# Sample-row output projection in the mix stage: stacked high and low operands, split by column half, with a new residual addition

A Trainium2 kernel in raw Bass, reviewed for correctness before it was run.

## The reference

~~~python
import jax, jax.numpy as jnp
from jax import lax
import numpy as np
D_MODEL = 1024
BATCH = 1
SEQ = 2048
DEPTH = 1
DEC_BATCH = 8
DEC_SEQ = 1
PAST_LEN = 4096
PAGE_SIZE = 128
HEAD_DIM = 64
CONV_WIDTH = D_MODEL // 4
CONV_K = 3
FOX_WIDTH = D_MODEL // 2
FOX_HEADS = FOX_WIDTH // HEAD_DIM
MEM_WIDTH = D_MODEL // 4
MEM_HEADS = MEM_WIDTH // HEAD_DIM
MEM_LEN = 256
MIX_WIDTH = CONV_WIDTH + FOX_WIDTH + MEM_WIDTH
D_FF = -(-8 * D_MODEL // (3 * 256)) * 256
Q_BLOCK = 128
EPS = 1e-6
IN_SIZES = (CONV_WIDTH, CONV_WIDTH, CONV_WIDTH, FOX_WIDTH, FOX_WIDTH, FOX_WIDTH, FOX_HEADS, MEM_WIDTH)
IN_WIDTH = sum(IN_SIZES)
kernel_name = "hymba_conv_fox_memory_decode_step"
def _normalize(x):
    xf = x.astype(jnp.float32)
    return xf * lax.rsqrt(jnp.mean(xf * xf, axis=-1, keepdims=True) + EPS)
def rmsnorm(x, g):
    return (_normalize(x) * g.astype(jnp.float32)).astype(x.dtype)
def split_proj(h, w_in, b_f):
    p = h @ w_in
    offs = [int(o) for o in np.cumsum(IN_SIZES)[:-1]]
    b_c, c_c, h_c, q, k, v, f_logit, q_m = jnp.split(p, offs, axis=-1)
    B, T = h.shape[0], h.shape[1]
    q = q.reshape(B, T, FOX_HEADS, HEAD_DIM)
    k = k.reshape(B, T, FOX_HEADS, HEAD_DIM)
    v = v.reshape(B, T, FOX_HEADS, HEAD_DIM)
    q_m = q_m.reshape(B, T, MEM_HEADS, HEAD_DIM)
    logf = jax.nn.log_sigmoid((f_logit + b_f).astype(jnp.float32))
    return b_c, c_c, h_c, q, k, v, logf, q_m
def causal_conv(buf, conv_w, n_out):
    out = conv_w[0] * buf[:, 0:n_out]
    for i in range(1, CONV_K):
        out = out + conv_w[i] * buf[:, i:i + n_out]
    return out
def fox_prompt(q, k, v, logf):
    B, S, H, Dh = q.shape
    scale = Dh ** -0.5
    c = jnp.cumsum(logf, axis=1)
    ck = jnp.transpose(c, (0, 2, 1))
    n_blk = S // Q_BLOCK
    qb = q.reshape(B, n_blk, Q_BLOCK, H, Dh).transpose(1, 0, 2, 3, 4)
    cqb = ck.reshape(B, H, n_blk, Q_BLOCK).transpose(2, 0, 1, 3)
    kpos = jnp.arange(S)
    def block(args):
        qi, cqi, bi = args
        s = jnp.einsum('bqhd,bkhd->bhqk', qi, k).astype(jnp.float32) * scale
        s = s + cqi[..., :, None] - ck[:, :, None, :]
        qpos = bi * Q_BLOCK + jnp.arange(Q_BLOCK)
        mask = kpos[None, :] <= qpos[:, None]
        p = jax.nn.softmax(jnp.where(mask, s, -jnp.inf), axis=-1)
        return jnp.einsum('bhqk,bkhd->bqhd', p.astype(v.dtype), v)
    o = lax.map(block, (qb, cqb, jnp.arange(n_blk)))
    return o.transpose(1, 0, 2, 3, 4).reshape(B, S, H * Dh)
def fox_sample(q, k_new, v_new, logf_new, k_past, v_past, logf_past):
    B, T, H, Dh = q.shape
    P = k_past.shape[1]
    scale = Dh ** -0.5
    k_all = jnp.concatenate([k_past.astype(k_new.dtype), k_new], axis=1)
    v_all = jnp.concatenate([v_past.astype(v_new.dtype), v_new], axis=1)
    lf_all = jnp.concatenate([logf_past.astype(jnp.float32), logf_new], axis=1)
    c = jnp.transpose(jnp.cumsum(lf_all, axis=1), (0, 2, 1))
    cq = c[:, :, P:]
    s = jnp.einsum('bqhd,bkhd->bhqk', q, k_all).astype(jnp.float32) * scale
    s = s + cq[..., :, None] - c[:, :, None, :]
    kpos = jnp.arange(P + T)
    qpos = P + jnp.arange(T)
    mask = kpos[None, :] <= qpos[:, None]
    p = jax.nn.softmax(jnp.where(mask, s, -jnp.inf), axis=-1)
    o = jnp.einsum('bhqk,bkhd->bqhd', p.astype(v_all.dtype), v_all)
    return o.reshape(B, T, H * Dh)
def mem_attention(q_m, mem_k, mem_v):
    B, T = q_m.shape[0], q_m.shape[1]
    s = jnp.einsum('bqhd,bmhd->bhqm', q_m, mem_k.astype(q_m.dtype)).astype(jnp.float32) * (HEAD_DIM ** -0.5)
    p = jax.nn.softmax(s, axis=-1)
    o = jnp.einsum('bhqm,bmhd->bqhd', p.astype(q_m.dtype), mem_v.astype(q_m.dtype))
    return o.reshape(B, T, MEM_WIDTH)
def mem_kv(mem, mem_norm_g, w_mem_kv):
    kv = rmsnorm(mem, mem_norm_g) @ w_mem_kv
    mk, mv = jnp.split(kv, [MEM_WIDTH], axis=-1)
    B = mem.shape[0]
    return mk.reshape(B, MEM_LEN, MEM_HEADS, HEAD_DIM), mv.reshape(B, MEM_LEN, MEM_HEADS, HEAD_DIM)
def mix_out(y_conv, y_fox, y_mem, out_norm_g, w_out):
    y = jnp.concatenate([_normalize(y_conv), _normalize(y_fox), _normalize(y_mem)], axis=-1)
    y = (y * out_norm_g.astype(jnp.float32)).astype(y_conv.dtype)
    return y @ w_out
def swiglu(h, w_gate, w_up, w_down):
    return (jax.nn.silu(h @ w_gate) * (h @ w_up)) @ w_down
def setup_inputs(seed: int = 0) -> dict:
    key = jax.random.key(seed)
    ks = jax.random.split(key, 24)
    n_pages = PAST_LEN // PAGE_SIZE
    n_pool = (DEC_BATCH * n_pages * 5) // 4
    f32 = jnp.float32
    nrm = lambda k, shape, s=1.0: jax.random.normal(k, shape, f32) * s
    page_table = jax.random.permutation(ks[0], n_pool)[:DEC_BATCH * n_pages].reshape(DEC_BATCH, n_pages).astype(jnp.int32)
    return {
        "x_prompt": nrm(ks[1], (BATCH, SEQ, D_MODEL)),
        "x_sample": nrm(ks[2], (DEC_BATCH, DEC_SEQ, D_MODEL)),
        "mem_prompt": nrm(ks[3], (BATCH, MEM_LEN, D_MODEL)),
        "cache_k": nrm(ks[4], (DEPTH, n_pool, PAGE_SIZE, FOX_HEADS, HEAD_DIM)),
        "cache_v": nrm(ks[5], (DEPTH, n_pool, PAGE_SIZE, FOX_HEADS, HEAD_DIM)),
        "cache_logf": jax.nn.log_sigmoid(2.0 + nrm(ks[6], (DEPTH, n_pool, PAGE_SIZE, FOX_HEADS), 1.0)),
        "state_conv": nrm(ks[7], (DEPTH, DEC_BATCH, CONV_K - 1, CONV_WIDTH)),
        "cache_mem_k": nrm(ks[8], (DEPTH, DEC_BATCH, MEM_LEN, MEM_HEADS, HEAD_DIM)),
        "cache_mem_v": nrm(ks[9], (DEPTH, DEC_BATCH, MEM_LEN, MEM_HEADS, HEAD_DIM)),
        "page_table": page_table,
        "norm1_g": 1.0 + nrm(ks[10], (DEPTH, D_MODEL), 0.1),
        "w_in": nrm(ks[11], (DEPTH, D_MODEL, IN_WIDTH), D_MODEL ** -0.5),
        "b_f": 2.0 + nrm(ks[12], (DEPTH, FOX_HEADS), 0.5),
        "conv_w": nrm(ks[13], (DEPTH, CONV_K, CONV_WIDTH), CONV_K ** -0.5),
        "mem_norm_g": 1.0 + nrm(ks[14], (DEPTH, D_MODEL), 0.1),
        "w_mem_kv": nrm(ks[15], (DEPTH, D_MODEL, 2 * MEM_WIDTH), D_MODEL ** -0.5),
        "out_norm_g": 1.0 + nrm(ks[16], (DEPTH, MIX_WIDTH), 0.1),
        "w_out": nrm(ks[17], (DEPTH, MIX_WIDTH, D_MODEL), MIX_WIDTH ** -0.5),
        "norm2_g": 1.0 + nrm(ks[18], (DEPTH, D_MODEL), 0.1),
        "w_gate": nrm(ks[19], (DEPTH, D_MODEL, D_FF), D_MODEL ** -0.5),
        "w_up": nrm(ks[20], (DEPTH, D_MODEL, D_FF), D_MODEL ** -0.5),
        "w_down": nrm(ks[21], (DEPTH, D_FF, D_MODEL), D_FF ** -0.5),
        "final_norm_g": 1.0 + nrm(ks[22], (D_MODEL,), 0.1),
    }
def reference(x_prompt, x_sample, mem_prompt, cache_k, cache_v, cache_logf, state_conv, cache_mem_k, cache_mem_v,
              page_table, norm1_g, w_in, b_f, conv_w, mem_norm_g, w_mem_kv, out_norm_g, w_out, norm2_g,
              w_gate, w_up, w_down, final_norm_g):
    xp, xs = x_prompt, x_sample
    n_past = page_table.shape[1] * cache_k.shape[2]
    nk_p, nv_p, nlf_p, nconv_p, nmk_p, nmv_p = [], [], [], [], [], []
    nk_s, nv_s, nlf_s, nconv_s = [], [], [], []
    for l in range(DEPTH):
        hp = rmsnorm(xp, norm1_g[l])
        b_c, c_c, h_c, q, k, v, logf, q_m = split_proj(hp, w_in[l], b_f[l])
        u = c_c * h_c
        buf = jnp.pad(u, ((0, 0), (CONV_K - 1, 0), (0, 0)))
        y_conv = b_c * causal_conv(buf, conv_w[l], xp.shape[1])
        y_fox = fox_prompt(q, k, v, logf)
        mk, mv = mem_kv(mem_prompt, mem_norm_g[l], w_mem_kv[l])
        y_mem = mem_attention(q_m, mk, mv)
        xp = xp + mix_out(y_conv, y_fox, y_mem, out_norm_g[l], w_out[l])
        xp = xp + swiglu(rmsnorm(xp, norm2_g[l]), w_gate[l], w_up[l], w_down[l])
        nk_p.append(k); nv_p.append(v); nlf_p.append(logf)
        nconv_p.append(buf[:, -(CONV_K - 1):]); nmk_p.append(mk); nmv_p.append(mv)
        hs = rmsnorm(xs, norm1_g[l])
        b_c, c_c, h_c, q, k, v, logf, q_m = split_proj(hs, w_in[l], b_f[l])
        u = c_c * h_c
        buf = jnp.concatenate([state_conv[l].astype(u.dtype), u], axis=1)
        y_conv = b_c * causal_conv(buf, conv_w[l], xs.shape[1])
        k_past = cache_k[l, page_table].reshape(xs.shape[0], n_past, FOX_HEADS, HEAD_DIM)
        v_past = cache_v[l, page_table].reshape(xs.shape[0], n_past, FOX_HEADS, HEAD_DIM)
        lf_past = cache_logf[l, page_table].reshape(xs.shape[0], n_past, FOX_HEADS)
        y_fox = fox_sample(q, k, v, logf, k_past, v_past, lf_past)
        y_mem = mem_attention(q_m, cache_mem_k[l], cache_mem_v[l])
        xs = xs + mix_out(y_conv, y_fox, y_mem, out_norm_g[l], w_out[l])
        xs = xs + swiglu(rmsnorm(xs, norm2_g[l]), w_gate[l], w_up[l], w_down[l])
        nk_s.append(k); nv_s.append(v); nlf_s.append(logf); nconv_s.append(buf[:, -(CONV_K - 1):])
    y_prompt = rmsnorm(xp, final_norm_g)
    y_sample = rmsnorm(xs, final_norm_g)
    return (y_prompt, y_sample,
            jnp.stack(nk_p), jnp.stack(nv_p), jnp.stack(nlf_p), jnp.stack(nconv_p),
            jnp.stack(nmk_p), jnp.stack(nmv_p),
            jnp.stack(nk_s), jnp.stack(nv_s), jnp.stack(nlf_s), jnp.stack(nconv_s))
_drawn_inputs = setup_inputs
def setup_inputs(seed=0):
    import zlib
    import numpy as np
    out = dict(_drawn_inputs(seed))
    spreads = {}
    factors = {}
    for name, (base, spread) in spreads.items():
        noise = np.random.default_rng([zlib.crc32(name.encode()), seed]).standard_normal(out[name].shape)
        drawn = base * np.exp(spread * noise) if base else spread * noise
        out[name] = __import__('jax').numpy.asarray(drawn.astype(out[name].dtype))
    for name, factor in factors.items():
        out[name] = (out[name] * factor).astype(out[name].dtype)
    return out
~~~

## The kernel before

This version passed the check below.

Parts that the change does not touch are left out, as marked.

~~~python
import itertools
from collections import namedtuple
from contextlib import ExitStack, contextmanager
import concourse.bass as bass
from concourse import mybir
F32 = mybir.dt.float32
F32R = mybir.dt.float32r
I32 = mybir.dt.int32
U32 = mybir.dt.uint32
ALU = mybir.AluOpType
ACT = mybir.ActivationFunctionType
AX = mybir.AxisListType
RMAX = bass.bass_isa.ReduceOp.max
RADD = bass.bass_isa.ReduceOp.add
ds = bass.ds
P = 128
D = 1024
SEQ = 2048
HD = 64
CW = 256
FW = 512
MW = 256
FH = FW // HD
MH = MW // HD
MEM = 256
DB = 8
PAGES = 32
D_FF = 2816
DT = D // P
NT = SEQ // P
QCH = 4
FT = D_FF // P
PAIRS = FT // 2
RAW = 2
RING = 3
SLOTS = 4
PGROUPS = PAGES // 4
EPS = 1e-6
SCALE = HD ** -0.5
CONVS = 4
NEG = -1.0e30
BIG = 3.0e38
BLK = 512
PAD = 2
QCOL = 3 * CW
KCOL = QCOL + FW
VCOL = KCOL + FW
FCOL = VCOL + FW
MCOL = FCOL
PW = MCOL + MW
# ... lines 51 to 53 left out
def stage(nc, names):
    with ExitStack() as ctx:
        sems = [ctx.enter_context(nc.semaphore(n)) for n in names.split()]
# ... lines 57 to 66 left out
SERIAL = [0]
def alloc(ctx, nc):
# ... lines 69 to 71 left out
    def sb(name, shape, dt=F32):
        return ctx.enter_context(nc.sbuf_tensor(own_name(name), shape, dt))
    def ps(name, shape, dt=F32):
        return ctx.enter_context(nc.psum_tensor(own_name(name), shape, dt))
# ... lines 76 to 115 left out
def project_all(nc, c, io, scratch, dec, shared, common, key_pages, last_page, first_head, y_first):
    W = 428
    NB = 6
    RAWS, SPLIT, XS, OUTS, KEYS = 3, 5, 5, 4, 4
    SPLIT_BEFORE, LOAD_BEFORE = 4, 6
    GATE0 = FCOL - (NB - 1) * W
    FIRST, SECOND = (1, 2, 3, 4, 0, 5), (5, 1, 2, 3, 4, 0)
    LOADED = FIRST + SECOND[1:]
    MEM_ITEMS = 8
    N_ITEMS = 4 * len(LOADED) + MEM_ITEMS
    MAIN = 2 * NB * 8
    STEPS = MAIN + MEM_ITEMS
    OPENING = 7
    SAMPLE, TILE0, MEM0 = 0, 1, 1 + NT
    UNITS = MEM0 + 2
    KEY_GROUPS = DB * PAGES // 4
    KEYS_FROM, KEYS_PACE = 15, 1.12
    MEM_AT = 40
    ENTRIES = [("page", g) for g in range(MEM_AT)] + [("mem", m) for m in range(2)] + [("page", g) for g in range(MEM_AT, KEY_GROUPS)]
    GATES_AT, OWN_AT, CUM_AT = 58, 76, 6
    NS, NM = DB * FH, DB * MH
# ... lines 137 to 166 left out
    MAIN_ROWS = count - 4
# ... lines 168 to 210 left out
    with ExitStack() as ctx:
# ... lines 212 to 249 left out
        PEAKS = NS + NM
# ... lines 251 to 818 left out
FIRST_AT = (0, 1, 3, 3, 5, 5, 6, 6, 7)
SECOND_AT = (0, 1, 2, 3, 4, 5, 7, 7)
THIRD_AT = (1, 1, 2, 3, 3, 4, 5, 7, 8, 8, 10, 14)
START_AT = (1, 2, 4, 4, 4, 4, 7, 8, 9, 9, 10, 10)
MEMORY_LEAD_AT = (1, 2, 2, 3, 4, 5, 6, 7, 11, 13)
MEMORY_AT = (0, 1, 1, 2, 3, 4, 4, 5, 6, 8)
# ... lines 825 to 852 left out
def attend(nc, c, a, io, scratch, dec, key_of, cache, last_page, y_first, first_root):
    LAG = 3
    BANKS = 3
    PARTS = 4
    PACE, SECOND_PAGES = 5.5, 21
# ... lines 858 to 870 left out
    SLOTS_ALL = slot + LAG + 4
# ... lines 872 to 927 left out
    AHEAD = PGROUPS * DB - 1
# ... lines 929 to 946 left out
    with ExitStack() as ctx:
# ... lines 948 to 954 left out
        with stage(nc, names) as (block, s):
# ... lines 956 to 1154 left out
            def _(pe):
# ... lines 1156 to 1193 left out
                def values(m):
# ... lines 1195 to 1202 left out
                    pe.matmul(ps_o[:, r0 * P:], v_st, a.p_hi[:, m % PARTS, r0 * P:], start=(u.j == 0), stop=False)
                    pe.matmul(ps_o[:, r0 * P:], v_st, a.p_lo[:, m % PARTS, r0 * P:], start=False, stop=is_last(u)).then_inc(s.pv, 1)
                for n in range(SLOTS_ALL):
                    m = unit_at(n)
                    if m is not None:
# ... lines 1208 to 1211 left out
                        for r in range(first_row(u), QCH):
                            turned = pe.transpose(out[:, r * P:(r + 1) * P], probs(u.head, QCH * u.ch + r, u.j * P, (u.j + 1) * P), c.ident[:])
                        turned.then_inc(s.turned, 1)
                    late = value_at(n - 1)
                    if late is not None and units[late].j == 0:
# ... lines 1217 to 1223 left out
                    if u:
# ... lines 1225 to 1227 left out
                        for r in range(QCH):
                            mm = pe.matmul(out[:, r * HD:(r + 1) * HD], a.o_t[:, k % 2, r * P:(r + 1) * P], c.fold[:], start=True, stop=True)
                        mm.then_inc(s.o_ready, 1)
                    for b in row_at(n):
                        pe.wait_ge(s.row_summed, b + 1)
# ... lines 1233 to 1238 left out
            def _(act):
# ... lines 1240 to 1242 left out
                def exps(piece):
# ... lines 1244 to 1246 left out
                    else:
                        act.wait_ge(s.made, mem_mins[piece])
                    for r, i in enumerate(piece.rows):
                        out = probs(piece.head, i, 0, (i + 1) * P if fox else MEM)
# ... lines 1251 to 1254 left out
                for n in range(SLOTS_ALL):
# ... lines 1256 to 1265 left out
                    if m is not None:
                        r0 = first_row(units[m])
                        act.wait_ge(s.turned, m + 1)
                        if m >= PARTS:
                            act.wait_ge(s.pv, m - PARTS + 1)
                        act.activation(a.p_hi[:, m % PARTS, r0 * P:], ps_t[:, bank_of["unit", m], r0 * P:], ACT.Copy).then_inc(s.t_hi, 1)
                    for item in items_at(n):
                        if isinstance(item, Turn):
# ... lines 1274 to 1288 left out
                            else:
                                act.activation(a.q_hi[:, item.j * BLK:(item.j + 1) * BLK], src, ACT.Copy, scale=-SCALE).then_inc(s.in_hi, 1)
                        elif isinstance(item, SplitV):
                            nk = NT if is_fox(item.head) else MEM // P
# ... lines 1293 to 1324 left out
            def _(dve):
                waited = set()
                def lows(piece):
                    p, parity = piece_index[piece], piece.head % 2
                    before = phase_of[piece]
                    if before and before not in waited:
                        waited.add(before)
                        dve.wait_ge(s.turned, before)
                    dve.wait_ge(s.scored, p + 1)
                    if not is_fox(piece.head):
                        i = piece.rows[0]
                        dve.tensor_reduce(a.low[:, parity, i:i + QCH], ps_s[:, p % 2, :].rearrange("p (r k) -> p r k", r=QCH), AX.X,
                                          ALU.min).then_inc(s.made, 1)
                        return
                    i, = piece.rows
# ... lines 1340 to 1346 left out
                    dve.tensor_tensor_reduce(probs(piece.head, i, piece.p0, piece.p1), ps_s[:, p % 2, 0:piece.p1 - piece.p0],
                                             a.neg_cum[:, piece.p0:piece.p1], -1.0, start, ALU.add, ALU.min, low).then_inc(s.min, 1)
                dve.memset(a.q_lo[HD:P, :].bitcast(F32), 0.0).then_inc(s.low_zeroed, 1)
                for n in range(SLOTS_ALL):
# ... lines 1351 to 1388 left out
                        dve.wait_ge(s.o_ready, k + 1)
                        if u.head:
                            dve.wait_ge(stored[u.ch], 16 * u.head)
                        dve.tensor_tensor(a.o_out[:, u.ch, :, :], ps_t[:, bank_of["fold", k], 0:QCH * HD].rearrange("p (r d) -> p r d", d=HD),
                                          a.inv[:, part].unsqueeze(2).to_broadcast([P, QCH, HD]), ALU.mult).then_inc(s.o_out, 1)
def combine(nc, c, io, scratch, dec, first, y_first, first_root, stock, lead):
    N = NT + 1
    SAMP = NT
    RAWS = 4
    NS, NM = DB * FH, DB * MH
    ROUNDS = DB // 2
    FIRST = 6
    IN_RESIDUAL = (4, 5)
    groups = [(0, CW), (CW, FW), (CW + FW, MW)]
    def rows_of(k):
        return DB if k == SAMP else P
    def y_landed(k):
        return sum(48 if j < CONVS else 32 for j in range(1, k + 1) if j % 3 == k % 3)
    def weight_landed(d):
        return 16 * (d // RAWS)
    def turned_columns(k):
        if k == SAMP:
            return [(COLUMNS[-1] + half * WIDTHS[-1] + PROMPT[-1], half * SHARE, (half + 1) * SHARE) for half in range(2)]
        split = min(max(STARTS[-1] + PROMPT[-1] - k * P, 0), P)
        return [(k * P + t0 + shift, t0, t1) for shift, t0, t1 in ((0, 0, split), (SHARE, split, P)) if t0 < t1]
    def turned_stores(k):
        return 16 * sum(len(turned_columns(j)) for j in range(k % 2, k + 1, 2))
    with ExitStack() as ctx:
        sb, psum = alloc(ctx, nc)
        xn, gain_t = sb("x_normed", [P, D]), c.gain_t
        ss_x, rstd_x = sb("x_sum_squares", [P, N]), sb("x_rstd", [P, N])
        w_hi, w_lo = sb("wo_hi", [P, DT, D], F32R), sb("wo_lo", [P, DT, D], F32R)
        raw = first.rearrange("p a d n -> p (a d n)").rearrange("p (r n) -> p r n", r=RAWS)
        mem_v = raw.rearrange("p a (b t c) -> p (a b) t c", b=2, t=2)
        yn_even = sb("y_normed_even", [P, D])
        y_later, x = sb("y", [P, 2, D]), sb("x_res", [P, 3, D])
        y = (y_first, y_later[:, 0], y_later[:, 1])
        yn, junk = (yn_even, sb("y_normed_odd", [P, D])), sb("squares", [P, D])
        y_halves = c.halves[:].rearrange("p (k s d t) -> p k s d t", k=2, s=2, d=DT)
        h_first, base_first = first_operands(c.halves)
        combos_second = second_combos(lead)
        sample_y = sample_halves(c.halves)
        _, _, _, sample_squares = sample_tail(stock)
        at = 0
        rows, at = stock[:, at:at + PW], at + PW
        own, at = stock[:, at:at + 4 * MW].rearrange("p (r i n) -> p r i n", r=2, i=2), at + 4 * MW
        state, at = stock[:, at:at + 3 * CW].rearrange("p (k n) -> p k n", k=3), at + 3 * CW
        weighted, at = stock[:, at:at + 3 * CW].rearrange("p (k n) -> p k n", k=3), at + 3 * CW
        own_head, at = stock[:, at:at + MW], at + MW
        pick = stock[:, at:at + DB * DB].rearrange("p (a b) -> p a b", a=DB)
        at = S1 * PART
        fox_rows, at = stock[:, at:at + FW], at + FW
        new_value, at = stock[:, at:at + FW], at + FW
        last, at = stock[:, at:at + 2 * CW], at + 2 * CW
        last_u, at = stock[:, at:at + CW], at + CW
# ... lines 1444 to 1446 left out
        ch_second = stock[:, at:at + 6 * CW].rearrange("p (k n) -> p k n", k=3)
        ch = (sb("conv_c_h", [P, 3, 2 * CW])[:], ch_second)
        total_u = sb("conv_sum", [P, CW])
        conv_w = stock[:, PARTS_END + 2 * DT * P:PARTS_END + 2 * DT * P + 3 * CW].rearrange("p (k n) -> p k n", k=3)
        parts, combos = token_parts(stock), weight_combos(stock)
        ss, rstd = sb("sum_squares", [P, N, 3]), sb("rstd", [P, N, 3])
        sm, ones_8 = sb("sums", [P, NS + NM]), sb("ones_8", [P, DB])
        small, wide = sb("small", [P, 2, FH]), sb("wide", [P, DB, FH])
        h_out = sb("h_turned", [P, 2, DT, P])
        ps_t, ps_y = psum("ps_turned", [P, 2, BLK]), psum("ps_y", [P, 2, D])
        ps_m, ps_s = psum("ps_m", [P, 2, MW]), psum("ps_s", [P, 2, MW])
        names = ("w_in0 w_in1 w_in2 w_in3 w_hi w_lo conv_w_in conv_in0 conv_in1 y_in0 y_in1 y_in2 x_in0 x_in1 x_in2 st0 st1 st2 "
                 "conv conv_step squared var rstd normed turned y_hi y_lo made res "
                 "ahead h_st0 h_st1 gain_t_in x_squared x_var x_rstd x_normed h_turned h_made s_in v_in own_step state_done zeroed picked summed all_sum inverted m_made masked added link s_conv s_row last_done s_stored tokens_in tok_step t_step lead_hi lead_lo")
        with stage(nc, names) as (block, s):
            w_in = (s.w_in0, s.w_in1, s.w_in2, s.w_in3)
            conv_in, y_in, x_in = (s.conv_in0, s.conv_in1), (s.y_in0, s.y_in1, s.y_in2), (s.x_in0, s.x_in1, s.x_in2)
            stored, h_stored = (s.st0, s.st1, s.st2), (s.h_st0, s.h_st1)
            def y_part(k, low, d0, d1):
                return sample_y[:, low, d0:d1] if k == SAMP else y_halves[:, k % 2, low, d0:d1]
            def raw_at(d):
                if d in IN_RESIDUAL:
                    return x[:, d - 3, :]
                return raw[:, d if d < RAWS else d - 6, :]
            def turned_rows(k, j):
                return ps_t[:, j, :].rearrange("p (d t) -> p d t", d=4)[:, :, 0:rows_of(k)]
            @block.sync
            def _(sp):
                def tile(k):
                    row = k * P
                    if k >= CONVS:
                        conv_inputs(k)
                    if k == 3:
                        sp.wait_ge(s.turned, 2)
                    if k > 3:
                        sp.wait_ge(s.normed, k - 3)
                    if k < CONVS:
                        sp.dma_start(y[k % 3][:, 0:CW], scratch.conv[row:row + P, :]).then_inc(y_in[k % 3], 16)
                    sp.dma_start(y[k % 3][:, CW:CW + FW], scratch.fox[row:row + P, :]).then_inc(y_in[k % 3], 16)
                    sp.dma_start(y[k % 3][:, CW + FW:D], scratch.mem[row:row + P, :]).then_inc(y_in[k % 3], 16)
                def conv_inputs(k):
                    row = k * P
                    if k >= CONVS + 2:
                        sp.wait_ge(s.conv, k - CONVS - 1)
                    sp.dma_start(gate[:, k % 2, :], scratch.proj[row + PAD:row + PAD + P, 0:CW]).then_inc(conv_in[k % 2], 16)
                    for back in range(3):
# ... lines 1493 to 1497 left out
                def residual_rows(k):
# ... lines 1499 to 1501 left out
                    if k == SAMP:
                        sp.dma_start(x[0:DB, k % 3, :], io.x_sample).then_inc(x_in[k % 3], 16)
                    else:
                        sp.dma_start(x[:, k % 3, :], io.x_prompt[k * P:(k + 1) * P, :]).then_inc(x_in[k % 3], 16)
                def store(k):
                    sp.wait_ge(s.res, k + 1)
                    sp.dma_start(scratch.x1[k * P:k * P + rows_of(k), :], x[0:rows_of(k), k % 3, :]).then_inc(c.last_x if k == SAMP else stored[k % 3], 16)
                def store_turned(k):
                    sp.wait_ge(s.h_made, 2 * k + 2)
# ... lines 1511 to 1573 left out
            def _(pool):
# ... lines 1575 to 1584 left out
                def ahead_combos(g, half):
# ... lines 1586 to 1593 left out
                    else:
# ... lines 1595 to 1597 left out
                        pool.tensor_tensor(t["t4"], b21, t["t2"], ALU.subtract)
                def conv(k):
                    steps = 4 * (k - CONVS)
                    pool.wait_ge(conv_in[k % 2], 64 * ((k - CONVS) // 2 + 1))
                    if k == CONVS:
                        pool.wait_ge(s.conv_w_in, 48)
                    pool.tensor_tensor(u, ch[k % 2][:, :, 0:CW], ch[k % 2][:, :, CW:2 * CW], ALU.mult).then_inc(s.conv_step, 1)
                    pool.wait_ge(s.conv_step, steps + 1)
                    pool.tensor_tensor(u, u, conv_w, ALU.mult).then_inc(s.conv_step, 1)
                    pool.wait_ge(s.conv_step, steps + 2)
                    pool.tensor_tensor(total_u[:], u[:, 2, :], u[:, 1, :], ALU.add).then_inc(s.conv_step, 1)
                    pool.wait_ge(s.conv_step, steps + 3)
                    pool.tensor_tensor(total_u[:], total_u[:], u[:, 0, :], ALU.add).then_inc(s.conv_step, 1)
                    pool.wait_ge(s.conv_step, steps + 4)
                    pool.wait_ge(s.normed, k - 3)
                    pool.tensor_tensor(y[k % 3][:, 0:CW], total_u[:], gate[:, k % 2, :], ALU.mult).then_inc(s.conv, 1)
                def root(k):
                    pool.wait_ge(s.squared, k)
                    for m, (_, width) in enumerate(groups):
                        scaled = pool.tensor_scalar(rstd[:, k, m:m + 1], ss[:, k, m:m + 1], 1.0 / width, EPS, ALU.mult, ALU.add)
                    scaled.then_inc(s.var, 1)
                    pool.wait_ge(s.var, k)
                    pool.tensor_tensor(rstd[:, k, :], rstd[:, k, :], c.minus_half[:].to_broadcast([P, 3]), ALU.pow).then_inc(s.rstd, 1)
                def x_root(k):
                    n = rows_of(k)
# ... lines 1623 to 1658 left out
            def _(act):
# ... lines 1660 to 1667 left out
                def square(k):
                    if k == SAMP:
                        act.wait_ge(s.s_row, 1)
                    else:
                        if k >= CONVS:
                            act.wait_ge(s.conv, k - CONVS + 1)
                        act.wait_ge(y_in[k % 3], y_landed(k))
                    if k >= 2:
                        act.wait_ge(s.squared, k - 1)
                    for m, (at, width) in enumerate(groups):
                        done = act.activation(junk[:, at:at + width], y[k % 3][:, at:at + width], ACT.Square, accum_out=ss[:, k, m:m + 1])
                    done.then_inc(s.squared, 1)
                def normalise(k):
                    act.wait_ge(s.rstd, k)
                    if k >= 3:
                        act.wait_ge(s.turned, 2 * k - 2)
                    for m, (at, width) in enumerate(groups):
                        done = act.activation(yn[k % 2][:, at:at + width], y[k % 3][:, at:at + width], ACT.Copy, scale=rstd[:, k, m:m + 1])
                    done.then_inc(s.normed, 1)
                def turned_hi(k):
                    for j in range(2):
                        act.wait_ge(s.turned, 2 * k + j + 1)
                        if k >= 2 and j == 0:
                            act.wait_ge(s.made, k - 1)
                        act.activation(y_part(k, 0, 4 * j, 4 * j + 4), turned_rows(k, j), ACT.Copy).then_inc(s.y_hi, 1)
                def square_x(k):
                    n = rows_of(k)
                    act.wait_ge(s.res, k + 1)
                    if k >= 1:
                        act.wait_ge(s.h_turned, 2 * k)
# ... lines 1698 to 1713 left out
                    turned_hi(k)
                    if k + 1 < N:
                        square(k + 1)
                    else:
                        act.wait_ge(s.tokens_in, 64)
                        act.activation(h_first[:, 0], parts[:, A11, :, 0:WIDTHS[0]], ACT.Copy).then_inc(s.lead_hi, 1)
                        act.wait_ge(s.ahead, 32)
                        act.activation(base_first[:, 0], weight_blocks(first[:, 0])[0], ACT.Copy).then_inc(s.lead_hi, 1)
                    if k + 1 < N:
                        normalise(k + 1)
                    square_x(k - 1)
                    normalise_x(k - 1)
                act.wait_ge(s.res, N)
                act.wait_ge(s.h_turned, 2 * (N - 1))
                act.activation(xn[0:DB, :], x[0:DB, SAMP % 3, :], ACT.Square, accum_out=sample_squares[0:DB])
            @block.vector
            def _(dve):
                links = [0]
                def link(ins):
                    links[0] += 1
                    ins.then_inc(s.link, 1)
                    dve.wait_ge(s.link, links[0])
                def split_lo(d):
                    dve.wait_ge(s.w_hi, d + 1)
                    dve.scalar_tensor_tensor(out=w_lo[:, d, :], in0=raw_at(d), scalar=c.mix_gain[:, d:d + 1], in1=w_hi[:, d, :].bitcast(F32),
                                             op0=ALU.mult, op1=ALU.subtract).then_inc(s.w_lo, 1)
                def split(k):
                    for j in range(2):
                        dve.wait_ge(s.y_hi, 2 * k + j + 1)
                        dve.tensor_tensor(y_part(k, 1, 4 * j, 4 * j + 4), turned_rows(k, j), y_part(k, 0, 4 * j, 4 * j + 4).bitcast(F32),
                                          ALU.subtract).then_inc(s.y_lo, 1)
                def residual(k):
                    n = DB if k == SAMP else P
                    dve.wait_ge(s.made, k + 1)
                    dve.wait_ge(x_in[k % 3], 16 * (k // 3 + 1))
                    dve.tensor_tensor(x[0:n, k % 3, :], ps_y[0:n, k % 2, :], x[0:n, k % 3, :], ALU.add).then_inc(s.res, 1)
                def turned_x(k):
                    n = rows_of(k)
                    if k == 0:
                        dve.wait_ge(s.gain_t_in, 16)
                    if k >= 2:
                        dve.wait_ge(h_stored[k % 2], turned_stores(k - 2))
                    for j in range(2):
                        dve.wait_ge(s.h_turned, 2 * k + j + 1)
                        dve.tensor_tensor(h_out[:, k % 2, 4 * j:4 * j + 4, 0:n], ps_t[:, j, 0:4 * n].rearrange("p (d t) -> p d t", d=4),
                                          gain_t[:, 4 * j:4 * j + 4].unsqueeze(2).to_broadcast([P, 4, n]), ALU.mult).then_inc(s.h_made, 1)
                mem = dec.mem_scores[:].rearrange("p (b t h) -> p b t h", b=DB, t=2)
                heads = [DB, FH, HD]
                def by_head(ap):
# ... lines 1763 to 1793 left out
                def own_rows(r):
# ... lines 1795 to 1797 left out
                    if r >= 2:
                        dve.wait_ge(s.added, r - 1)
                    dve.tensor_tensor(own[0:MH, r % 2], ps_m[0:MH], own_head[0:MH, :].unsqueeze(1).to_broadcast([MH, 2, MW]), ALU.mult).then_inc(s.masked, 1)
                def sample_row():
                    at = y[SAMP % 3][0:DB, :]
                    dve.wait_ge(s.normed, SAMP - 3)
                    dve.tensor_tensor(at[:, 0:CW], weighted[0:DB, 2, :], rows[0:DB, 0:CW], ALU.mult)
                    dve.tensor_tensor(by_head(at[:, CW:CW + FW]), by_head(new_value[0:DB, :]), dec.r_fox[0:DB, :].unsqueeze(2).to_broadcast(heads), ALU.mult)
                    dve.wait_ge(s.added, ROUNDS)
                    dve.tensor_tensor(by_head(at[:, CW + FW:D]), by_head(ps_s[0:DB, 0, :]), dec.r_mem[0:DB, :].unsqueeze(2).to_broadcast([DB, MH, HD]),
                                      ALU.mult).then_inc(s.s_row, 1)
# ... lines 1809 to 1826 left out
                        sample_inverse()
                    if k == 5:
                        sample_fox()
                    if FIRST < k <= FIRST + ROUNDS:
                        own_rows(k - FIRST - 1)
                    if k == SAMP - 4:
                        sample_row()
                dve.wait_ge(s.lead_hi, 1)
                dve.tensor_tensor(h_first[:, 1], parts[:, A11, :, 0:WIDTHS[0]], h_first[:, 0].bitcast(F32), ALU.subtract).then_inc(s.lead_lo, 1)
                dve.wait_ge(s.lead_hi, 2)
                dve.tensor_tensor(base_first[:, 1], weight_blocks(first[:, 0])[0], base_first[:, 0].bitcast(F32), ALU.subtract)
                turned_x(N - 2)
                residual(SAMP)
            @block.tensor
            def _(pe):
                def turn(k):
                    rows = yn[k % 2] if k else y_first
                    if k >= 1:
                        pe.wait_ge(s.normed, k)
                    for j in range(2):
                        if k >= 1:
                            pe.wait_ge(s.y_lo, 2 * k - 1 + j)
                        if k >= 3:
                            pe.wait_ge(s.h_made, 2 * (k - 3) + j + 1)
                        for d in range(4):
                            turned = pe.transpose(ps_t[:, j, d * P:(d + 1) * P], rows[:, (4 * j + d) * P:(4 * j + d + 1) * P], c.ident[:])
                        turned.then_inc(s.turned, 1)
                def turn_x(k):
                    n = rows_of(k)
                    pe.wait_ge(s.x_normed, k + 1)
                    for j in range(2):
                        pe.wait_ge(s.y_lo, 2 * min(k + 2, N - 1) + j + 1)
                        if k >= N - 2:
                            pe.wait_ge(s.h_made, 2 * k - 1 + j)
                        for d in range(4):
                            turned = pe.transpose(ps_t[:, j, d * n:(d + 1) * n], xn[0:n, (4 * j + d) * P:(4 * j + d + 1) * P], c.ident[0:n, 0:n])
                        turned.then_inc(s.h_turned, 1)
                def mem_values(r):
                    if r == 0:
# ... lines 1866 to 1868 left out
                    for i in range(2):
                        b = 2 * r + i
                        for t in range(2):
                            mm = pe.matmul(ps_m[0:MH, i, :], dec.mem_scores[:, (2 * b + t) * MH:(2 * b + t + 1) * MH], mem_v[:, b, t, :],
                                           start=(t == 0), stop=(t == 1))
                    mm.then_inc(s.m_made, 1)
                def own_sums(r):
                    if r == 0:
                        pe.wait_ge(s.inverted, 1)
                    pe.wait_ge(s.masked, r + 1)
                    for i in range(2):
                        b = 2 * r + i
                        mm = pe.matmul(ps_s[0:DB, 0, :], pick[0:MH, b, :], own[0:MH, r % 2, i, :], start=(b == 0), stop=(b == DB - 1))
                    mm.then_inc(s.added, 1)
                turn(0)
                for k in range(N):
                    if k >= 2:
                        pe.wait_ge(s.res, k - 1)
                    for d in range(DT):
                        if k == 0:
                            pe.wait_ge(s.w_lo, d + 1)
                        if d % 4 == 0:
                            pe.wait_ge(s.y_lo, 2 * k + d // 4 + 1)
                        if d == 1 and k >= 2:
                            turn_x(k - 2)
                        if d == (4 if k else 6) and k + 1 < N:
                            turn(k + 1)
                        if d == DT - 1 and k == N - 1:
                            turn_x(N - 2)
                        for e in range(2):
                            cols = slice(e * BLK, (e + 1) * BLK)
                            out = ps_y[0:rows_of(k), k % 2, cols]
                            y_hi, y_lo = y_part(k, 0, d, d + 1)[:, 0], y_part(k, 1, d, d + 1)[:, 0]
                            pe.matmul(out, y_hi, w_hi[:, d, cols], start=(d == 0), stop=False)
                            pe.matmul(out, y_hi, w_lo[:, d, cols], start=False, stop=False)
                            mm = pe.matmul(out, y_lo, w_hi[:, d, cols], start=False, stop=(d == DT - 1))
                    mm.then_inc(s.made, 1)
                    if k == 3:
                        pe.wait_ge(s.picked, DB + 1)
                        pe.wait_ge(s.summed, 1)
                        pe.matmul(ps_s[0:DB, 1, 0:NS + NM], ones_8[:], sm[:], start=True, stop=True).then_inc(s.all_sum, 1)
# ... lines 1910 to 1914 left out
WIDTHS = (344, 344, 340)
PROMPT = (344, 344, 336)
BASES = (0, 344, 688)
STARTS = (0, 688, 1376)
COLUMNS = (0, 688, 1376)
SHARE = DB // 2
PAIRED = SEQ // 2
HALVES = ("a11", "a12", "a21", "a22")
ORDER = ("b11", "t2", "t3", "t1", "b21", "t4", "b22")
SLOT = {"t2": 0, "t3": 1, "t1": 2, "t4": 3}
BASE = ({"b21": 4, "b22": 5}, {"b11": 4, "b21": 5, "b22": 6})
TOKENS = SEQ + DB
PART = DT // 2 * max(WIDTHS)
PARTS_END = 6 * PART
A11, A12, S3, A22, S1, S2 = range(6)
LAST_STORES = 16
LEAD = 9 * max(WIDTHS)
def second_combos(lead):
    return lead[:, D:D + 2 * DT * P].rearrange("p (c d n) -> p c d n", c=4, d=DT // 2)
def token_parts(stock):
    return stock[:, 0:PARTS_END].rearrange("p (i d t) -> p i d t", i=6, d=DT // 2)
def first_operands(halves):
    h, n = DT // 2, WIDTHS[0]
    both = halves[:].rearrange("p (s x) -> p s x", s=2)
    tokens = both[:, :, 0:h * n].rearrange("p s (d t) -> p s d t", d=h)
    base = both[:, :, h * n:h * n + h * P].rearrange("p s (d n) -> p s d n", d=h)
    return tokens, base
def sample_halves(halves):
    at = DT // 2 * (WIDTHS[0] + P)
    return halves[:, at:at + 2 * DT * DB].rearrange("p (s d t) -> p s d t", s=2, d=DT)
def sample_tail(stock):
    at = PARTS_END + 2 * DT * P
    rows, turned = stock[:, at:at + P], stock[:, at + P:at + P + DT * DB].rearrange("p (d t) -> p d t", d=DT)
    at += P + DT * DB
    return rows, turned, stock[:, at:at + DB], stock[:, at + DB:at + DB + 1]
def down_halves(halves, j, pair):
    first, at = 8, 8 + 2 * j * P
    return halves[:, first:at].rearrange("p (k j t) -> p k j t", k=2, j=j), halves[:, at:at + 3 * j * pair + P - pair]
def weight_combos(stock):
    return stock[:, PARTS_END:PARTS_END + 2 * DT * P].rearrange("p (c d n) -> p c d n", c=4, d=DT // 2)
def load_tokens(sp, scratch, stock, sc, first_in, others_in):
    n, part = WIDTHS[sc], token_parts(stock)
# ... lines 1957 to 1967 left out
PASSES = ("m2", "m5", "m4", "m3", "m1", "m6", "m7")
KEPT = ("m1", "m2", "m5", "m3", "m6", "m7", "m4")
PILE = 10
# ... lines 1971 to 1985 left out
def gate_up(nc, c, io, scratch, raw, stock, lead):
    SC, ITEMS, M = len(WIDTHS), 2 * PAIRS, len(ORDER)
    N = SC * ITEMS
    W = max(WIDTHS)
    H = DT // 2
    with ExitStack() as ctx:
# ... lines 1992 to 2008 left out
        with stage(nc, names) as (block, s):
# ... lines 2010 to 2030 left out
            def shape(ap):
                return ap.rearrange("p m d n -> p (m d) n")
            def h_part(m, low, n):
                return h_rest[low][:, m - 1, :, 0:n] if m else h_first[:, low, :, 0:n]
            def operands(b, name):
# ... lines 2036 to 2058 left out
            def _(sp):
# ... lines 2060 to 2072 left out
                def down_ahead():
                    pile, acts, _ = down_buffers(stock)
                    sp.wait_ge(s.h_lo, M * SC - 1)
                    for j in range(PILE):
                        sp.dma_start(pile[:, j, :], down_rows(io.w_down)[:, 0, j, 0:BLK]).then_inc(s.ahead, 16)
                    sp.dma_start(acts[0], scratch.act_c[KEPT.index(PASSES[0]), 0]).then_inc(s.ahead, 16)
                sp.wait_ge(c.last_x, 16)
# ... lines 2080 to 2384 left out
def down(nc, c, io, scratch, common, stock):
    MS, TILES, SLOTS_W, STAGES, BANKS = len(PASSES), PAIRED // P, 14, 3, 5
    N, J = MS * TILES, PAIRS
    ENTRIES = MS * J
    HALF = (slice(0, 6), slice(6, J))
    QUARTER = (slice(0, 3), slice(3, 6), slice(6, 8), slice(8, J))
    SAMP, FOLD = (5, 6), 7
    SAMP_AT = 3
    SAMP_SETS = {"m2": (0, 2), "m4": (0, 1), "m5": (1, 2), "m3": (1, 0)}
    PAIR = 2 * DB
    ADDED = {"m2": ((1, 0, ALU.add), (1, 1, ALU.subtract)), "m4": ((0, 0, ALU.add), (1, 0, ALU.add)),
             "m5": ((0, 0, ALU.subtract), (0, 1, ALU.add)), "m3": ((0, 1, ALU.add), (1, 1, ALU.add)),
             "m1": ((0, 0, ALU.add), (1, 1, ALU.add)), "m6": ((1, 1, ALU.add),), "m7": ((0, 0, ALU.add),)}
    LEFT, RIGHT = slice(0, BLK), slice(BLK, D)
    ALONE = {"m2": (0, LEFT), "m5": (1, RIGHT)}
    DONE_FROM = N - 2 * TILES
    AHEAD = 4
# ... lines 2402 to 2746 left out
def decoder_step(nc, io):
    def dram(name, shape):
        return nc.dram_tensor(name, shape, F32, kind="Internal").ap()
# ... lines 2750 to 2755 left out
    with ExitStack() as whole:
# ... lines 2757 to 2768 left out
        c = group(halves=halves, gain_t=gain_t, mix_gain=mix_gain, ident=ident, minus_half=minus_half, ident_r=early_sb("ident_r", [P, P], F32R), causal_r=early_sb("causal_r", [P, P], F32R),
# ... lines 2770 to 2772 left out
                  gathered=whole.enter_context(nc.semaphore("gathered")), kept=whole.enter_context(nc.semaphore("kept")),
                      first_q=whole.enter_context(nc.semaphore("first_q")), first_k=whole.enter_context(nc.semaphore("first_k")),
                      first_v=whole.enter_context(nc.semaphore("first_v")),
                  last_h=whole.enter_context(nc.semaphore("last_h")), last_x=whole.enter_context(nc.semaphore("last_x")),
                  chunk_stored=tuple(whole.enter_context(nc.semaphore(f"chunk_stored{k}")) for k in range(NT // QCH)),
                  row_stored=tuple(whole.enter_context(nc.semaphore(f"row_stored{k}")) for k in range(2)),
                  mix_gain_in=whole.enter_context(nc.semaphore("mix_gain_in")),
                  conv_stored=whole.enter_context(nc.semaphore("conv_stored")),
                  w_out_in=tuple(whole.enter_context(nc.semaphore(f"w_out_in{k}")) for k in range(2)),
                  last_act=whole.enter_context(nc.semaphore("last_act")), last_act_s=whole.enter_context(nc.semaphore("last_act_s")))
# ... lines 2783 to 2816 left out
_INS = ["x_prompt", "x_sample", "mem_prompt", "cache_k", "cache_v", "cache_logf", "state_conv", "cache_mem_k", "cache_mem_v",
        "page_table", "norm1_g", "w_in", "b_f", "conv_w", "mem_norm_g", "w_mem_kv", "out_norm_g", "w_out", "norm2_g",
        "w_gate", "w_up", "w_down", "final_norm_g"]
_OUTS = {"y_prompt": (SEQ, D), "y_sample": (DB, D), "proj": (PAD + SEQ, PW), "samp": (DB, PW), "mem_kv": (MEM, 2 * MW),
         "new_logf": (SEQ, FH), "new_logf_s": (DB, FH), "new_conv": (PAD, CW), "new_conv_s": (DB, PAD, CW)}
_FLAT = {"x_prompt": (SEQ, D), "x_sample": (DB, D), "mem_prompt": (MEM, D), "w_in": None, "conv_w": None, "w_mem_kv": None,
         "w_out": None, "w_gate": None, "w_up": None, "w_down": None, "final_norm_g": (1, D)}
def kernel(**inputs):
# ... lines 2825 to 2829 left out
    for name in _INS:
# ... lines 2831 to 2834 left out
        io[name] = nc.dram_tensor(f"in_{name}", a.shape, mybir.dt.from_np(a.dtype), kind="ExternalInput").ap()
    for name, shape in _OUTS.items():
        io[name] = nc.dram_tensor(f"out_{name}", shape, F32, kind="ExternalOutput").ap()
# ... lines 2838 to 2850 left out
~~~

## The change

The eight decode rows used three matmul passes per depth block and column half, because the high and low parts of the activations were separate stationary operands. The change lays the two parts out so that one 40-column slice holds the high part in columns 0 to 7 and the low part of the same depth block in columns 32 to 39. Two matmuls per block and half then produce all the products, the low sums landing on PSUM rows 32 to 39. The column half becomes the outer loop, so ScalarE can copy out the low rows and VectorE can add both parts to the residual of the first half while TensorE works on the second.

~~~diff
--- before.py
+++ after.py
@@ -1397,8 +1397,9 @@
     RAWS = 4
     NS, NM = DB * FH, DB * MH
     ROUNDS = DB // 2
     FIRST = 6
+    LOW_ROWS = 4 * DB
     IN_RESIDUAL = (4, 5)
     groups = [(0, CW), (CW, FW), (CW + FW, MW)]
     def rows_of(k):
         return DB if k == SAMP else P
@@ -1427,8 +1428,9 @@
         y_halves = c.halves[:].rearrange("p (k s d t) -> p k s d t", k=2, s=2, d=DT)
         h_first, base_first = first_operands(c.halves)
         combos_second = second_combos(lead)
         sample_y = sample_halves(c.halves)
+        sample_parts = sample_y.rearrange("p (g s d t) -> p g s d t", g=2, s=2, d=4)
         _, _, _, sample_squares = sample_tail(stock)
         at = 0
         rows, at = stock[:, at:at + PW], at + PW
         own, at = stock[:, at:at + 4 * MW].rearrange("p (r i n) -> p r i n", r=2, i=2), at + 4 * MW
@@ -1455,16 +1457,16 @@
         h_out = sb("h_turned", [P, 2, DT, P])
         ps_t, ps_y = psum("ps_turned", [P, 2, BLK]), psum("ps_y", [P, 2, D])
         ps_m, ps_s = psum("ps_m", [P, 2, MW]), psum("ps_s", [P, 2, MW])
         names = ("w_in0 w_in1 w_in2 w_in3 w_hi w_lo conv_w_in conv_in0 conv_in1 y_in0 y_in1 y_in2 x_in0 x_in1 x_in2 st0 st1 st2 "
-                 "conv conv_step squared var rstd normed turned y_hi y_lo made res "
+                 "high_added low_out conv conv_step squared var rstd normed turned y_hi y_lo made res "
                  "ahead h_st0 h_st1 gain_t_in x_squared x_var x_rstd x_normed h_turned h_made s_in v_in own_step state_done zeroed picked summed all_sum inverted m_made masked added link s_conv s_row last_done s_stored tokens_in tok_step t_step lead_hi lead_lo")
         with stage(nc, names) as (block, s):
             w_in = (s.w_in0, s.w_in1, s.w_in2, s.w_in3)
             conv_in, y_in, x_in = (s.conv_in0, s.conv_in1), (s.y_in0, s.y_in1, s.y_in2), (s.x_in0, s.x_in1, s.x_in2)
             stored, h_stored = (s.st0, s.st1, s.st2), (s.h_st0, s.h_st1)
             def y_part(k, low, d0, d1):
-                return sample_y[:, low, d0:d1] if k == SAMP else y_halves[:, k % 2, low, d0:d1]
+                return sample_parts[:, d0 // 4, low] if k == SAMP else y_halves[:, k % 2, low, d0:d1]
             def raw_at(d):
                 if d in IN_RESIDUAL:
                     return x[:, d - 3, :]
                 return raw[:, d if d < RAWS else d - 6, :]
@@ -1722,8 +1724,11 @@
                     if k + 1 < N:
                         normalise(k + 1)
                     square_x(k - 1)
                     normalise_x(k - 1)
+                for e in range(2):
+                    act.wait_ge(s.made, N - 1 + e + 1)
+                    act.activation(junk[0:DB, e * BLK:(e + 1) * BLK], ps_y[LOW_ROWS:LOW_ROWS + DB, SAMP % 2, e * BLK:(e + 1) * BLK], ACT.Copy).then_inc(s.low_out, 1)
                 act.wait_ge(s.res, N)
                 act.wait_ge(s.h_turned, 2 * (N - 1))
                 act.activation(xn[0:DB, :], x[0:DB, SAMP % 3, :], ACT.Square, accum_out=sample_squares[0:DB])
             @block.vector
@@ -1746,8 +1751,18 @@
                     n = DB if k == SAMP else P
                     dve.wait_ge(s.made, k + 1)
                     dve.wait_ge(x_in[k % 3], 16 * (k // 3 + 1))
                     dve.tensor_tensor(x[0:n, k % 3, :], ps_y[0:n, k % 2, :], x[0:n, k % 3, :], ALU.add).then_inc(s.res, 1)
+                def sample_residual():
+                    dve.wait_ge(x_in[SAMP % 3], 16 * (SAMP // 3 + 1))
+                    for e in range(2):
+                        own = x[0:DB, SAMP % 3, e * BLK:(e + 1) * BLK]
+                        dve.wait_ge(s.made, N - 1 + e + 1)
+                        dve.tensor_tensor(own, ps_y[0:DB, SAMP % 2, e * BLK:(e + 1) * BLK], own, ALU.add).then_inc(s.high_added, 1)
+                        dve.wait_ge(s.high_added, e + 1)
+                        dve.wait_ge(s.low_out, e + 1)
+                        added = dve.tensor_tensor(own, own, junk[0:DB, e * BLK:(e + 1) * BLK], ALU.add)
+                    added.then_inc(s.res, 1)
                 def turned_x(k):
                     n = rows_of(k)
                     if k == 0:
                         dve.wait_ge(s.gain_t_in, 16)
@@ -1835,9 +1850,9 @@
                 dve.tensor_tensor(h_first[:, 1], parts[:, A11, :, 0:WIDTHS[0]], h_first[:, 0].bitcast(F32), ALU.subtract).then_inc(s.lead_lo, 1)
                 dve.wait_ge(s.lead_hi, 2)
                 dve.tensor_tensor(base_first[:, 1], weight_blocks(first[:, 0])[0], base_first[:, 0].bitcast(F32), ALU.subtract)
                 turned_x(N - 2)
-                residual(SAMP)
+                sample_residual()
             @block.tensor
             def _(pe):
                 def turn(k):
                     rows = yn[k % 2] if k else y_first
@@ -1879,12 +1894,30 @@
                     for i in range(2):
                         b = 2 * r + i
                         mm = pe.matmul(ps_s[0:DB, 0, :], pick[0:MH, b, :], own[0:MH, r % 2, i, :], start=(b == 0), stop=(b == DB - 1))
                     mm.then_inc(s.added, 1)
+                def sample_products():
+                    pe.wait_ge(s.y_lo, 2 * N)
+                    for e in range(2):
+                        cols = slice(e * BLK, (e + 1) * BLK)
+                        out = ps_y[0:LOW_ROWS + DB, SAMP % 2, cols]
+                        for d in range(DT):
+                            if e == 0 and d == 1:
+                                turn_x(N - 3)
+                            if e and d == DT - 1:
+                                turn_x(N - 2)
+                            at = d // 4 * 2 * LOW_ROWS + d % 4 * DB
+                            both = sample_y[:, at:at + LOW_ROWS + DB]
+                            pe.matmul(out, both, w_hi[:, d, cols], start=(d == 0), stop=False)
+                            mm = pe.matmul(out, both, w_lo[:, d, cols], start=False, stop=(d == DT - 1))
+                        mm.then_inc(s.made, 1)
                 turn(0)
                 for k in range(N):
                     if k >= 2:
                         pe.wait_ge(s.res, k - 1)
+                    if k == SAMP:
+                        sample_products()
+                        continue
                     for d in range(DT):
                         if k == 0:
                             pe.wait_ge(s.w_lo, d + 1)
                         if d % 4 == 0:
@@ -1892,10 +1925,8 @@
                         if d == 1 and k >= 2:
                             turn_x(k - 2)
                         if d == (4 if k else 6) and k + 1 < N:
                             turn(k + 1)
-                        if d == DT - 1 and k == N - 1:
-                            turn_x(N - 2)
                         for e in range(2):
                             cols = slice(e * BLK, (e + 1) * BLK)
                             out = ps_y[0:rows_of(k), k % 2, cols]
                             y_hi, y_lo = y_part(k, 0, d, d + 1)[:, 0], y_part(k, 1, d, d + 1)[:, 0]
@@ -1940,9 +1971,9 @@
     base = both[:, :, h * n:h * n + h * P].rearrange("p s (d n) -> p s d n", d=h)
     return tokens, base
 def sample_halves(halves):
     at = DT // 2 * (WIDTHS[0] + P)
-    return halves[:, at:at + 2 * DT * DB].rearrange("p (s d t) -> p s d t", s=2, d=DT)
+    return halves[:, at:at + 2 * DT * DB]
 def sample_tail(stock):
     at = PARTS_END + 2 * DT * P
     rows, turned = stock[:, at:at + P], stock[:, at + P:at + P + DT * DB].rearrange("p (d t) -> p d t", d=DT)
     at += P + DT * DB
~~~

## The check

The check is the build for the chip, then a run in the instruction-level simulator with its race detector on. The run must end, and the outputs must be finite and agree with the reference within bounds. The ways it can end:

A. it passes
B. a data race: two accesses to the same memory (SBUF, PSUM or DRAM) that nothing orders, a PSUM bank conflict among them
C. a semaphore race: a wait that different increments can meet, or an increment or clear that is not ordered with a wait and can change what the wait sees
D. deadlock or hang: instructions wait on each other for ever, whether the build finds the cycle, the simulator stops, or the run times out
E. NaN or inf turns up in an output or on the way
F. wrong values: finite, but they differ from the reference by more than the check allows
G. a read of memory that was never written or still holds another tile's data, or an access out of bounds
H. the build refuses the kernel: no space, an operand or instruction that the hardware rules do not allow, or a check of the builder such as low-precision accumulation
I. the chip stops the program with an error

## The review, before the run

**Layout.** `sample_halves` now returns 128 flat columns, and `sample_parts` views them as (g, s, d, t) with strides 64, 32, 8, 1. For block d, `at = d // 4 * 2 * LOW_ROWS + d % 4 * DB` is the high block, and `at + 32` is the low block of the same d. The largest slice is 88 to 128, which ends exactly at the region's end. Columns 8 to 31 of each slice belong to other blocks. They only feed PSUM rows 8 to 31, which nobody reads. `y_part(SAMP, low, 4*j, ...)` gives [P, 4, 8], matching `turned_rows`. The only use of `sample_halves` in the code shown is in `combine`.

**Uninitialised or early reads.** The first slice already touches high columns of other blocks. `pe.wait_ge(s.y_lo, 2 * N)` waits for 34, which is two increments for each of 17 tiles. Each low split waits for its `y_hi`, so both parts are complete. The region occupies halves columns 1888 to 2016. `h_first` and `base_first` end at 1888 and restart at 2048, so the lead writes miss it. It overlaps the even tile buffer, but `turned_hi(16)` waits for `made` 15, when tile 14 has been read.

**Arithmetic.** Rows 0 to 7 hold hi·w_hi + hi·w_lo, and rows 32 to 39 hold lo·w_hi + lo·w_lo. Their sum is the old result plus the small lo·lo term. The start flag is set once per bank at `d == 0`, and stop is on the last `w_lo` matmul. Each half is one full 512-column bank.

**Counts.** `made` reaches 16 after tile 15, then 17 and 18. The new waits `N - 1 + e + 1` are 17 and 18 on both engines. `low_out` and `high_added` each reach 2 against waits of 1 and 2. `res` still gains one for the sample, reaching 17 for the store and the final square. That increment sits on the last add; the earlier half's add precedes it on VectorE, the idiom `sample_row` already uses.

**PSUM reuse.** Buffer 0 was last read by `residual(14)`, and PE waits for `res` 15 before `sample_products`. While PE writes the second bank, the readers are in the first.

**`junk`.** ScalarE last wrote it in `square(SAMP)`. `normalise(SAMP)` then waits for `rstd` 16, which Pool raises after `squared` 16, so the overwrite is ordered. VectorE reads it after `low_out`. The waits in `square_x` protect `xn`, which suggests that it does not write `junk`.

**In-place add.** The second add reads what the first wrote, and `dve.wait_ge(s.high_added, e + 1)` orders the pair. `own` is local to the function and does not disturb the outer buffer.

**Deadlock.** `turn_x(N - 3)` already needed `y_lo` 33 and 34, so the single wait for 34 adds no cycle. `turn_x(N - 2)` needs `x_normed` 16, which ScalarE produces before its new copy loop, and `h_made` 29 and 30 from `turned_x(14)`. VectorE runs `turned_x(N - 2)` before `sample_residual`, and its transposes precede `made` 18 on PE. The `continue` skips the tail of the PE loop body, where part is not shown. `own_sums` must already be finished there, because `sample_row` waits for `added` at `SAMP - 4`.

**Least trusted place.** After `made` 17 + e, VectorE reads `ps_y[0:DB, ...]` and ScalarE reads `ps_y[LOW_ROWS:LOW_ROWS + DB, ...]` of the same bank with nothing between them. The Trainium skill's page "PSUM — Partial Sum Buffer" places collisions per bank and 32-partition quadrant, and reports different quadrants of one bank as clean. Rows 0 to 7 are quadrant 0 and rows 32 to 39 are quadrant 1, so the pair is legal. A detector that tracked whole banks would object.

**Build rules.** ScalarE reads from partition 32 and writes at partition 0, an aligned start. Both SBUF inputs of the second add start at partition 0. The PE output starts at 0 with 40 rows.

Chances: A 74%, B 13%, C 1%, D 3%, E 1%, F 3%, G 1%, H 3%, I 1%.

Forecast: A

## The result

The version passed the check. It also gave the right result on a Trainium2 chip.

## An earlier try

An earlier version of this change deadlocked:

~~~text
DeadlockException: Deadlock detected!
simulate(): machine quiescent with 16 timeline(s) still parked — deadlock:
  core 0 I-21846: parked on SemWait { wait: SyncWait { sync_type: semaphore, id: 165, ant_name: Some("h_made"), wait_mode: sem_ge_imm, wait_value: Some(30), wait_reg: None }, receive_overhead_ns: 0 }
  core 0 I-22189: parked on SemWait { wait: SyncWait { sync_type: semaphore, id: 170, ant_name: Some("x_squared"), wait_mode: sem_ge_imm, wait_value: Some(16), wait_reg: None }, receive_overhead_ns: 35 }
  core 0 I-22191: parked on DeviceAcquire { device: Engine { engine: Pool, component: WAIT_STAGE }, role: OTHER, parts: DeviceParts { mask: 65535, mode: 0 } }
  core 0 I-22193: parked on DeviceAcquire { device: Engine { engine: Pool, component: WAIT_STAGE }, role: OTHER, parts: DeviceParts { mask: 65535, mode: 0 } }
  core 0 I-22544: parked on DeviceAcquire { device: Engine { engine: Activation, component: WAIT_STAGE }, role: OTHER, parts: DeviceParts { mask: 65535, mode: 0 } }
  core 0 I-22544: parked on SemWait { wait: SyncWait { sync_type: semaphore, id: 166, ant_name: Some("h_turned"), wait_mode: sem_ge_imm, wait_value: Some(30), wait_reg: None }, receive_overhead_ns: 8 }
[cut]
~~~

From that version to this one:

~~~diff
--- before.py
+++ after.py
@@ -1895,18 +1895,20 @@
                         b = 2 * r + i
                         mm = pe.matmul(ps_s[0:DB, 0, :], pick[0:MH, b, :], own[0:MH, r % 2, i, :], start=(b == 0), stop=(b == DB - 1))
                     mm.then_inc(s.added, 1)
                 def sample_products():
                     pe.wait_ge(s.y_lo, 2 * N)
                     for e in range(2):
                         cols = slice(e * BLK, (e + 1) * BLK)
                         out = ps_y[0:LOW_ROWS + DB, SAMP % 2, cols]
                         for d in range(DT):
+                            if e == 0 and d == 1:
+                                turn_x(N - 3)
                             if e and d == DT - 1:
                                 turn_x(N - 2)
                             at = d // 4 * 2 * LOW_ROWS + d % 4 * DB
                             both = sample_y[:, at:at + LOW_ROWS + DB]
                             pe.matmul(out, both, w_hi[:, d, cols], start=(d == 0), stop=False)
                             mm = pe.matmul(out, both, w_lo[:, d, cols], start=False, stop=(d == DT - 1))
                         mm.then_inc(s.made, 1)
                 turn(0)
                 for k in range(N):
~~~

## Which parts matter

Each of these was run through the same check:

- the change without its part at lines 1466 to 1726 (from `return sample_y[:, low, d0:d1] if k == SAMP else y_halves[:, k % 2, lo`) of the kernel before: was refused by the build ("IndexError: too many indices for AP: access pattern is 2-dimensional, but 3 were indexed /   line 1660, in combine: @block.scalar /   line 1716, in _: turned_hi(k)")
- the change without its part at lines 1750 to 1839 (from `def turned_x(k):`) of the kernel before: failed with a data race ("PsumBankConflict: PSUM bank conflict (core 0): DVE READ(ps_y_92) and the earlier PE WRITE(ps_y_92) both use PSUM bank 3, partitions 0-31, and nothing orders them: the earlier instruction is PE instruction #6984 and engine DVE is only synchronized with PE instructions through #6982. Two engines may not access one 2048-byte PSUM bank within the same 32-partition quadrant at the same time, reads included and whether or not their bytes overlap (here partitions 0-39 on PE and 0-7 on DVE): the bank is one single-ported RAM per partition and the hardware does n")
- the change without its part at lines 1883 to 1887 (from `turn(0)`) of the kernel before: deadlocked ("DeadlockException: Deadlock detected! / simulate(): machine quiescent with 8 timeline(s) still parked — deadlock: /   core 0 I-21848: parked on SemWait { wait: SyncWait { sync_type: semaphore, id: 165, ant_name: Some("h_made"), wait_mode: sem_ge_imm, wait_value: Some(32), wait_reg: None }, receive_overhead_ns: 0 }")

## Why

**TensorE's last trip.** `if k == SAMP:` / `sample_products()` / `continue` bypasses the loop in which `if d == 1 and k >= 2:` / `turn_x(k - 2)` stood. Trips 2 to 15 call `turn_x(0)` to `turn_x(13)`, and each call raises `h_turned` twice, giving 28. The earlier try made only `turn_x(N - 2)`, that is `turn_x(15)`, on the last trip.

On ScalarE, at k = 16, `square_x(15)` comes before `normalise_x(15)` and waits through `act.wait_ge(s.h_turned, 2 * k)` for 30. On TensorE, `turn_x(15)` stands just before the last pair of matmuls of the second half, and its first wait is `pe.wait_ge(s.x_normed, k + 1)`, that is 16. ScalarE therefore waited for transposes, and the only call left on TensorE waited for what ScalarE produces after its wait. The message shows `h_turned` parked at 30. The parked `h_made` 30 fits `store_turned(14)`, `2 * k + 2`. TensorE's own line is not in the part printed. The cure, `if e == 0 and d == 1:` / `turn_x(N - 3)`, is the whole difference to the passing version, so this try decides the point.

The run without the part at `turn(0)` removes `sample_products`, while the old call of `turn_x(N - 2)` stays deleted. The generic loop still makes `turn_x(14)`, so `h_made` passes 30 and stops short of 32, as reported. By the code, `made` would also end at 17 against a wait for 18. This deadlock says nothing about the operand slices.

**`made` per column half.** The count is 16 after tile 15, 17 after the first half and 18 after the second. `dve.wait_ge(s.made, N - 1 + e + 1)` and ScalarE's equal wait let each reader into one bank only once TensorE has finished there. With the old `residual(SAMP)`, VectorE waits for 17 and then reads both halves. That run gave `PsumBankConflict` on bank 3, DVE READ against PE WRITE. Bank 3 is the second half if PSUM is laid out in order of allocation.

**Two readers of one bank.** VectorE reads rows 0 to 7 and ScalarE rows 32 to 39, with nothing between them. The tool's rule names "the same 32-partition quadrant", and `LOW_ROWS = 4 * DB` is 32, so the readers are in different quadrants. Low sums on rows 8 to 15 would have put both readers in quadrant 0 (not run).

**Operand slices.** For block d the low part lies 32 columns after the high part. The largest `at` is 88, and 88 + 40 = 128 is the end of the region. `pe.wait_ge(s.y_lo, 2 * N)` makes all 128 columns written before the first 40-column slice, which already spans other blocks. A wait for block 0's group alone would cover `at` 0 to 24, but not the slices of the second group (not run).

**Old indexing.** Leaving `y_part` unchanged fails in the build, because `sample_y` is now two-dimensional. That run stops before it can test `low_out`.

**Sums and residual.** Rows 0 to 7 and 32 to 39 add up to the former three products plus lo·lo. `high_added` orders the in-place pair, and `low_out` orders ScalarE's copy before VectorE's second add. `res` rises once, so the store and the final square still see 17.

**Not settled.** No run removes `high_added`, `low_out` or the `y_lo` wait alone. The numerical margin is not shown, nor is any gain in speed. The left-out lines, such as the rest of `square_x`, are covered only by the pass and the chip run as a whole.

## On a chip

A simulator pass leaves open whether simultaneous ScalarE and VectorE reads of one bank in different quadrants are clean on silicon; the Trainium skill's page "PSUM — Partial Sum Buffer" reports such pairs measured clean, and this version gave the right result on a Trainium2 chip. The code also lets the last add's `res` stand for the first half's second add, which carries no increment of its own; the chip run is consistent with that order but does not isolate it.

## The review in hindsight

The forecast was right. The deciding steps were the `made` count of 17 and 18 per half, and placing the two readers in quadrants 0 and 1. The bank-conflict message of the left-out run states the detector's rule per quadrant, and the pass with two unordered readers agrees with it, so the place marked as least trusted is closed.

The deadlock paragraph has one real gap. It says that "`turn_x(N - 2)` needs `x_normed` 16, which ScalarE produces before its new copy loop", and never asks what ScalarE needs first. `square_x(15)` waits for `h_turned` 30, and with `turn_x(0)` to `turn_x(13)` alone the count is 28. Without the line `turn_x(N - 3)` the stage thus cannot end.

The review discussed that call only for its `y_lo` waits. Apart from the sentence that names `turn_x(N - 3)`, the same paragraph could have been written about the earlier try, which deadlocked there. Both lines, `act.wait_ge(s.h_turned, 2 * k)` and the removed `turn_x(k - 2)` trip, were in view. The 3% for D was reached without that count.

The inference that `square_x` does not write `junk` concerned left-out lines; the review marked it as a suggestion, and the race detector raised nothing.

## What to carry to other kernels

When one trip of a loop is taken out into its own path, list every side call that the generic body made on that trip and count its semaphore over all trips: one missing `turn_x` left 28 against a wait for 30 and stopped the kernel. When a completion increment is split into one per half, recount every reader's wait against the last half that it reads; a reader that kept the old single wait met the producer in the second bank. Two engines may read one PSUM bank together only from different 32-partition quadrants, so work out the row offsets in partitions.
